# A change to a kernel

A Trainium2 kernel in raw Bass. Each change is traced through the code before it is run; then its result is given, and at the end why.

## The inputs

From the reference program:

~~~python
D_MODEL = 1024
BATCH = 1
SEQ = 2048
DEPTH = 1
DEC_BATCH = 8
DEC_SEQ = 8
PAST_LEN = 4096
PAGE_SIZE = 128
HEAD_DIM = 64
ATTN_WIDTH = D_MODEL // 2
N_HEADS = ATTN_WIDTH // HEAD_DIM
N_KV_HEADS = 2
Q_PER_KV = N_HEADS // N_KV_HEADS
KV_WIDTH = N_KV_HEADS * HEAD_DIM
N_IDX_HEADS = 4
IDX_DIM = 64
TOPK_MAX = 256
Q_BLOCK = 128
ROPE_THETA = 10000.0
SSM_WIDTH = D_MODEL - ATTN_WIDTH
SSM_GROUP = 16
N_SSM_GROUPS = SSM_WIDTH // SSM_GROUP
SSM_STATE = 64
DT_MIN = 1e-3
DT_MAX = 1e-1
D_FF = 4 * D_MODEL
RMS_EPS = 1e-6
NEG = -1e30
OFF_Q = 0
OFF_K = OFF_Q + ATTN_WIDTH
OFF_V = OFF_K + KV_WIDTH
OFF_QI = OFF_V + KV_WIDTH
OFF_KI = OFF_QI + N_IDX_HEADS * IDX_DIM
OFF_WI = OFF_KI + IDX_DIM
OFF_U = OFF_WI + N_IDX_HEADS
IN_WIDTH = OFF_U + SSM_WIDTH
kernel_name = 'hymba_dsa_s5_decoder_step'
~~~

The reference program's inputs, by name, type and shape:

~~~text
x_prompt: float32 [1, 2048, 1024]
x_sample: float32 [8, 8, 1024]
cache_k: float32 [1, 320, 128, 2, 64]
cache_v: float32 [1, 320, 128, 2, 64]
cache_kidx: float32 [1, 320, 128, 64]
state_ssm_re: float32 [1, 8, 32, 64]
state_ssm_im: float32 [1, 8, 32, 64]
page_table: int32 [8, 32]
norm_mix_pre: float32 [1, 1024]
w_in: float32 [1, 1024, 1604]
lambda_re: float32 [1, 32, 64]
lambda_im: float32 [1, 32, 64]
log_dt: float32 [1, 32]
b_re: float32 [1, 32, 64, 16]
b_im: float32 [1, 32, 64, 16]
c_re: float32 [1, 32, 16, 64]
c_im: float32 [1, 32, 16, 64]
d_skip: float32 [1, 512]
w_glu: float32 [1, 512, 512]
b_glu: float32 [1, 512]
w_out: float32 [1, 1024, 1024]
norm_mix_post: float32 [1, 1024]
norm_ffn_pre: float32 [1, 1024]
w_up: float32 [1, 1024, 4096]
w_down: float32 [1, 4096, 1024]
norm_ffn_post: float32 [1, 1024]
~~~

## The kernel

This version passes the check below. Parts that the changes do not touch are left out, as marked.

~~~python
from contextlib import ExitStack
import numpy as np
import concourse.bass as bass
from concourse import mybir
from concourse.alu_op_type import AluOpType as ALU
ACT = mybir.ActivationFunctionType
AX = mybir.AxisListType
F32 = mybir.dt.float32
F32R = mybir.dt.float32r
I32 = mybir.dt.int32
BF16 = mybir.dt.bfloat16
I8 = mybir.dt.int8
P = 128
D = 1024
KD = D // P
SEQ = 2048
NPT = SEQ // P
NT = NPT + 1
NTOK = NT * P
DECB, DECT = 8, 8
NS = DECB * DECT
PAST = 4096
PAGE = 128
NPAGE = PAST // PAGE
HD = 64
# ... lines 26 to 30 left out
G, GC, SS = 32, 16, 64
GP = G // 2
CH = 8
NCH = NTOK // CH
NCP = SEQ // CH
# ... lines 36 to 41 stand in the diff
    dve.wait_ge(step, done + 1)
    dve.tensor_tensor(tmp, y, y, ALU.mult).then_inc(step, 1)
    dve.wait_ge(step, done + 2)
    dve.tensor_tensor(tmp, tmp, mean, ALU.mult).then_inc(step, 1)
    dve.wait_ge(step, done + 3)
# ... lines 47 to 53 stand in the diff
        R = {n: sb(n, s) for n, s in (("kiT", [P, NTOK]), ("V", [P, NT, P]), ("wi", [P, NT, NIH]))}
        w_raw = sb("w_raw", [P, 2, IN_W])
        w_hi = sb("w_hi", [P, KD, IN_W], F32R)
# ... lines 57 to 89 left out
        xhi_ok, xlo_ok = sem("xhi_ok"), sem("xlo_ok")
        proj_ok, pr_ok = sem("proj_ok"), sem("pr_ok")
# ... lines 92 to 99 stand in the diff
                sp.wait_ge(ropei, 5 * t + 5)
                sp.wait_ge(ropeq, 4 * t + 4)
                m, ko, vo, io, a = (P, "k_p", "v_p", "ki_p", t * P) if t < NPT else (NS, "k_s", "v_s", "ki_s", 0)
                sp.dma_start(A[ko][a:a + m, :], qk[0:m, s, 8:10, :]).then_inc(out_ok[s], 16)
                sp.dma_start(A[io][a:a + m, :], qi[0:m, s, 4, :]).then_inc(out_ok[s], 16)
# ... lines 105 to 125 left out
            def _(sp):
# ... lines 127 to 133 left out
                for t in range(2, NT):
                    sp.wait_ge(xlo_ok, t - 1)
                    sp.wait_ge(sum_ok, t - 1)
# ... lines 137 to 143 stand in the diff
                store_tile(sp, NT - 1)
                store_keys(sp, NT - 3, NT)
                sp.wait_ge(te_ok, 4 * NT + 2)
                sp.dma_start(A["q_s_d"], q_s[:]).then_inc(stored, 16)
                sp.dma_start(A["kT_s_d"], k_s[:, 0:NS]).then_inc(stored, 16)
# ... lines 149 to 155 left out
            def _(act):
# ... lines 157 to 195 left out
                for t in range(NT):
                    if t + 1 < NT:
                        square_and_high(t + 1)
# ... lines 199 to 204 stand in the diff
                def low_part(t):
                    dve.wait_ge(xhi_ok, t + 1)
                    dve.tensor_tensor(xT_lo[:, t % 2], xT[:, t % 2], xT_hi[:, t % 2].bitcast(F32),
                                      ALU.subtract).then_inc(xlo_ok, 1)
# ... lines 209 to 213 left out
                def turned_low(t):
                    s = t % 2
                    if t >= 2:
                        dve.wait_ge(out_ok[s], 144 * (t // 2))
                    dve.wait_ge(te_ok, 4 * t + 1 if t < NT - 1 else 4 * t + 6)
# ... lines 219 to 224 stand in the diff
                    dve.tensor_scalar(w_raw[:, k % 2, :], w_raw[:, k % 2, :], gpre[:, k:k + 1], None,
                                      ALU.mult).then_inc(w_scaled, 1)
                    dve.wait_ge(w_hi_ok, k + 1)
                    dve.tensor_tensor(w_lo[:, k, :], w_raw[:, k % 2, :], w_hi[:, k, :].bitcast(F32),
                                      ALU.subtract).then_inc(w_lo_ok, 1)
                    if k == 1:
                        low_part(0)
                for t in range(NT):
# ... lines 233 to 246 left out
                    dve.tensor_copy(R["wi"][:, t, :], pr[:, s, OFF_WI:OFF_U]).then_inc(copied, 1)
                    dve.wait_ge(ropeq, 4 * t + 3)
                    if t >= 2:
                        dve.wait_ge(tr_ok, 2 * (t - 1))
                        dve.wait_ge(out_ok[s], 144 * (t // 2))
# ... lines 252 to 261 stand in the diff
                    cos = cs[:, s, None, 0:HD].to_broadcast([P, 5, HD])
                    sin = cs[:, s, None, HD:2 * HD].to_broadcast([P, 5, HD])
                    if t:
                        pool.wait_ge(ropei, 5 * t)
                    pool.tensor_tensor(t3[:], x, cos, ALU.mult).then_inc(ropei, 1)
# ... lines 267 to 275 left out
            def _(pe):
# ... lines 277 to 298 left out
                def turn(t):
# ... lines 300 to 323 left out
class Count:
    def __init__(self, eng, sem):
        self.eng, self.sem, self.n = eng, sem, 0
    def up(self, ins):
        ins.then_inc(self.sem, 1)
        self.n += 1
    def wait(self):
        self.eng.wait_ge(self.sem, self.n)
# ... lines 332 to 430 stand in the diff
                    sp.dma_start(MT[j * GC:(j + 1) * GC, :, j * GC:], KT[:, :, 0:(CH - j) * GC]).then_inc(mt_ok, 16)
# ... lines 432 to 438 stand in the diff
                    sp.dma_start(A["yt_d"][f], YT[:, 8 * f:8 * f + 8, :]).then_inc(y_st, 16)
                    sp.wait_ge(y_st, 16 * (f + 1))
                    for q in range(8):
                        sp.dma_start(zT[GC * q:GC * q + GC, f], A["yt_d"][f, :, q, :].rearrange("(l c) n -> c l n", c=GC)).then_inc(z_ld, 16)
                for i, (n0, n) in enumerate(BLOCKS):
                    k = -(-n * CH // P)
                    for f in range(4):
                        sp.wait_ge(so_ok, 4 * i + f + 1)
                        sp.dma_start(A["so_d"][4 * i:4 * i + k, :, f, :].rearrange("s p q -> p s q"),
                                     so[:, f, n0:n0 + n, :].rearrange("p n l -> p (n l)").rearrange("p (s q) -> p s q", q=P)).then_inc(so_st, 16)
                sp.wait_ge(fin_ok, 3)
                for k, name in ((0, "hp_re"), (1, "hp_im")):
                    sp.dma_start(A[name], fin_p[:, k]).then_inc(fin_st, 16)
                for k, name in ((0, "hs_re"), (1, "hs_im")):
# ... lines 453 to 473 stand in the diff
                    full[0] += 1
# ... lines 475 to 495 stand in the diff
                        if k >= 2:
                            act.wait_ge(so_ok, k - 1)
                        empty(gate[:, k % 2, 0:m], lambda b: b[:, 0:m], ACT.Sigmoid, bias=bglu[:, f:f + 1])
            @block.vector
            def _(dve):
# ... lines 501 to 556 stand in the diff
                    c.up(dve.tensor_tensor(r, r, S(X), ALU.mult))
                    tt(i, i, S(X), ALU.mult)
                for a, b in ((MAG, R8), (R8, R8), (R8, R8)):
# ... lines 560 to 598 stand in the diff
                        wr, wi = (w[:, v, k, :, AT[t]:AT[t] + P] for k in range(2))
                        c.wait()
                        c.up(dve.tensor_tensor(a, tr, wr, ALU.mult))
# ... lines 602 to 614 left out
                        c.up(dve.tensor_tensor(a, tr, wr, ALU.mult))
                        c.up(dve.tensor_tensor(b, ti, wi, ALU.mult))
# ... lines 617 to 622 stand in the diff
                        last = dve.tensor_tensor(h_i, d[:, :, 0:m], e[:, :, 0:m], ALU.add)
                        if t == 0:
                            c.up(last)
                            continue
                        last.then_inc(h_ok, 1)
                        c.up(dve.tensor_tensor(fin_p[:, 0, gs], a[:, :, m], b[:, :, m], ALU.subtract))
                        dve.tensor_tensor(fin_p[:, 1, gs], d[:, :, m], e[:, :, m], ALU.add).then_inc(fin_ok, 1)
# ... lines 630 to 637 stand in the diff
                    tt(fin_s[:, k], fin_s[:, k], x, ALU.add)
                dve.memset(sm[:, Y_, 0:1], 0.0).then_inc(fin_ok, 1)
                for i, (n0, n) in enumerate(BLOCKS):
# ... lines 641 to 646 left out
            def _(pe):
                filled = [0]
                def bank():
                    i = filled[0]
                    filled[0] += 1
# ... lines 652 to 657 stand in the diff
                        b = bank()
# ... lines 659 to 686 stand in the diff
                    for g in range(4 * q, 4 * q + 4):
                        out.append(bank()[:, 0:NALL])
                        pe.matmul(out[-1], MT[:, g, :], u8[:, g, :], start=True, stop=False)
                    pe.wait_ge(h_ok, q // 4 + 1)
# ... lines 691 to 706 left out
def blend(nc, A, ident):
    NG, NU, KQ = 4, DFF // P, 2
    ND = NU // KQ
    RING = 3
# ... lines 711 to 728 left out
        ts, out = SELECT[s], []
# ... lines 730 to 749 left out
    def feed_units(g):
        T = nt(g)
# ... lines 752 to 786 left out
    before = {u: None for u in feed}
# ... lines 788 to 891 left out
    for ts in SELECT:
# ... lines 893 to 901 left out
    for s, ts in enumerate(ATTEND):
# ... lines 903 to 925 left out
    with ExitStack() as ctx:
        KB = 1024
        SIDE = 44 * KB + 256
        MAIN = 128 * KB
# ... lines 930 to 934 left out
        ctx.enter_context(nc.sbuf_tensor("arena", [P, (SIDE + MAIN + 2048 + 64) // 4], F32))
# ... lines 936 to 941 left out
        X = [place_at(f"x_{n}", [P, KD, 512], F32R) for n in ("hi", "lo")]
        H = place_at("h", [P, 8 * 512], F32R)
        DN = place_at("dn", [P, 8 * 512], F32R)
        UP = place_at("up", [P, 4 * D], F32R)
# ... lines 946 to 948 left out
        part = place_at("part", [P, 2, 512])
# ... lines 950 to 961 left out
        trial, turn, count = place_at("trial", [P, 3], I32), place_at("turn", [P, 2], I32), place_at("count", [P, 2])
# ... lines 963 to 977 left out
        XS = [place_at(f"xs_{n}", [P, KD, NS], F32R) for n in ("hi", "lo")]
# ... lines 979 to 1005 left out
        o2, aTs = place_at("o2", [P, 2, HD]), place_at("aTs", [P, 4, P])
        assert at[0] <= base + MAIN, at[0] - base
        acc = lambda i: acc4[:, i, :] if i < 4 else accs[:]
        up = lambda c: (UP[:, (c % 2) * D:(c % 2) * D + D], UP[:, (2 + c % 2) * D:(3 + c % 2) * D])
# ... lines 1010 to 1041 left out
        sem = lambda n: ctx.enter_context(nc.semaphore(n + "_b"))
# ... lines 1043 to 1056 left out
        x2_st, y_st = [sem(f"x2_st{i}_") for i in range(5)], [sem(f"y_st{i}_") for i in range(5)]
# ... lines 1058 to 1071 left out
        wait = lambda eng, s, v: eng.wait_ge(s, v) if v > 0 else None
# ... lines 1073 to 1107 left out
        with nc.Block() as block:
            @block.sync
            def _(sp):
# ... lines 1111 to 1137 left out
                def feed_part(u):
# ... lines 1139 to 1166 left out
                    if kind == "E" and is_last(u):
                        sp.wait_ge(ring_full, all_down(g, ND - 1))
                        for i in tiles_of(g):
                            dst = UP[:, i * D:(i + 1) * D].bitcast(F32) if i < 4 else xs[:]
# ... lines 1171 to 1173 left out
                    if kind == "E" and u[3] == 4:
# ... lines 1175 to 1177 left out
                        dst, src = (A["y_p"][t * P:(t + 1) * P, :], acc(i)) if t < NPT else (A["y_s"], acc(i)[0:NS, :])
# ... lines 1179 to 1283 left out
                def bank(key):
                    n = bank_no[key]
                    if n >= RING:
                        engine, v = freed_by[n - RING]
                        pe.wait_ge(free[engine], v)
                    return ring[n % RING]
# ... lines 1290 to 1499 left out
            def _(act):
# ... lines 1501 to 1522 left out
                def behind(u):
# ... lines 1524 to 1531 left out
                    elif kind == "N":
                        g, i = u[1:]
                        for b in range(2):
                            act.wait_ge(ring_full, full_at((*u, b)))
                            x = ring[bank_no[*u, b] % RING][:].rearrange("p (a q) -> p a q", a=4)
                            dst = X[0][:, 4 * b:4 * b + 4, i * P:(i + 1) * P] if i < 4 else XS[0][:, 4 * b:4 * b + 4, :]
# ... lines 1538 to 1545 left out
                    elif kind == "D":
                        g, m, r = u[1:]
                        for h, i in down_banks(g)[2 * r:2 * r + 2]:
# ... lines 1549 to 1552 left out
                            if m == 0:
                                dst = acc(i)[:, 512 * h:512 * h + 512]
                            else:
                                dst = part[:, add_no[key] % 2, :]
# ... lines 1557 to 1682 left out
            def _(pool):
# ... lines 1684 to 1696 left out
                def add(u):
                    g, m, r = u[1:]
                    for h, i in down_banks(g)[2 * r:2 * r + 2]:
# ... lines 1700 to 1704 left out
                        dst = acc(i)[:, 512 * h:512 * h + 512]
# ... lines 1706 to 1767 left out
            def _(dve):
# ... lines 1769 to 1780 left out
                def behind(u):
# ... lines 1782 to 1792 left out
                    elif u[0] == "D":
                        g, m, r = u[1:]
                        for h, i in down_banks(g)[2 * r:2 * r + 2]:
# ... lines 1796 to 1799 left out
                            dst, x = acc(i)[:, 512 * h:512 * h + 512], ring[bank_no[key] % RING]
# ... lines 1801 to 1848 left out
                def settle(k, t, b):
# ... lines 1850 to 1860 left out
                    ins = dve.scalar_tensor_tensor(out=trial[:, new], in0=trial[:, now], scalar=as_int(flip), in1=turn[:, k:k + 1],
# ... lines 1862 to 2043 left out
def hybrid_layer(nc, A):
    A = dict(A)
    A["u_d"] = nc.dram_tensor("u_d", (NTOK, G * GC), F32).ap()
    for n in ("qh_d", "ql_d"):
        A[n] = nc.dram_tensor(n, (NT, P, 4, P), F32).ap()
    for n in ("kh_d", "kl_d"):
        A[n] = nc.dram_tensor(n, (P, NTOK), F32).ap()
    A["q_s_d"] = nc.dram_tensor("q_s_d", (P, 4, P), F32).ap()
    A["kT_s_d"] = nc.dram_tensor("kT_s_d", (P, NS), F32).ap()
    qi_d = nc.dram_tensor("qi_d", (NT, P, 2 * P), F32).ap()
# ... lines 2054 to 2056 left out
    A["kidx_d"] = nc.dram_tensor("kidx_d", (PAST // 1024, P, DECB, 512), F32).ap()
    for n, shape in (("kiT", (P, NTOK)), ("V", (P, NT, P)), ("wi_all", (P, NT, NIH))):
        A[n + "_d"] = nc.dram_tensor(n + "_d", shape, F32).ap()
    A["yt_d"] = nc.dram_tensor("yt_d", (4, P, 8, NCP + 2 * DECB), F32).ap()
# ... lines 2061 to 2075 stand in the diff
         "hs_re": (P, GP, DECB), "hs_im": (P, GP, DECB)}
def _layout(a):
    f = np.float32
# ... lines 2079 to 2096 left out
    return {
# ... lines 2098 to 2114 left out
        "g_post": np.tile(a["norm_mix_post"][0], (P, 1)), "g_ffn": np.tile(a["norm_ffn_post"][0], (P, 1)),
        "g_ffn_pre": np.tile(a["norm_ffn_pre"][0], (P, 1)),
# ... lines 2117 to 2133 left out
~~~

## The check

Each version is built for the chip and then run in the instruction-level simulator with its race detector on. The run must end, and the outputs must be finite and agree with the reference within bounds. A version can fail by a data race, a semaphore race, a deadlock, NaN or inf, wrong values, a read of memory that it has not written, or a refusal by the build. The simulator fills memory that was never written with NaN and refuses most reads of bytes that still belong to an earlier tile.

## Change 1, to the kernel above

~~~diff
--- before.py
+++ after.py
@@ -36,6 +36,10 @@
 NCU = NCP + DECB
 DFF = 4096
 EPS = 1e-6
+PI2_HI = 6.28125
+PI2_LO = float(2 * np.pi - PI2_HI)
+ROUND = 1.5 * 2.0 ** 23
+DT, MAG, TH, K1, K2, RS, RC, SIN, COS, AR, AI, DEN, CR, CI, X, Y_, W_, R8, PR, PI_, NAI = range(21)
 NEG = -1e30
 def inverse_root(dve, y, mean, root, tmp, step, done):
     dve.reciprocal(y, root).then_inc(step, 1)
@@ -47,7 +51,7 @@
     dve.tensor_scalar(tmp, tmp, -0.5, 1.5, ALU.mult, ALU.add).then_inc(step, 1)
     dve.wait_ge(step, done + 4)
     return dve.tensor_tensor(y, y, tmp, ALU.mult)
-def project_inputs(nc, A, ident, out_ok, stored):
+def project_inputs(nc, A, ident, out_ok, stored, par):
     with ExitStack() as ctx:
         sb = lambda n, s, d=F32: ctx.enter_context(nc.sbuf_tensor(n + "_sb1", s, d))
         sem = lambda n: ctx.enter_context(nc.semaphore(n))
@@ -92,8 +96,9 @@
         ropeq, ropei = sem("ropeq"), sem("ropei")
         tr_ok, te_ok = sem("tr_ok"), sem("te_ok")
         copied, turned_lo = sem("copied"), sem("turned_lo")
+        dt_ok, angles_ok, trig_ok, par_own = (sem(x) for x in ("dt_ok", "angles_ok", "trig_ok", "par_own"))
         spent = [*w_ld, w_scaled, w_hi_ok, w_lo_ok, g_ld, *x_ld, sum_ok, rs_mid, rs_ok, mean_ok, root_ok, xhi_ok, xlo_ok,
-                 proj_ok, pr_ok, ropeq, ropei, tr_ok, te_ok, copied, turned_lo]
+                 proj_ok, pr_ok, ropeq, ropei, tr_ok, te_ok, copied, turned_lo, dt_ok, angles_ok, trig_ok, par_own]
         with nc.Block() as block:
             def store_tile(sp, t):
                 s = t % 2
@@ -137,7 +142,13 @@
                     sp.wait_ge(ropeq, 4 * (t - 1))
                     sp.wait_ge(ropei, 5 * (t - 1))
                     load_tile(sp, t)
+                    if t == 2:
+                        for name in par.NAMES:
+                            sp.dma_start(par.tile[name][:], A[name]).then_inc(par.ld, 16)
+                        sp.dma_start(par.pages[:], A["page_table"]).then_inc(par.pages_ld, 16)
                     store_tile(sp, t - 2)
+                    if t >= 4:
+                        par.gather_keys(sp, range(6 * (t - 4), min(6 * (t - 3), 2 * NPAGE)), par.keys_sp)
                     if t == NT - 2:
                         store_keys(sp, 0, NT - 3)
                 store_tile(sp, NT - 2)
@@ -199,6 +210,14 @@
                     evacuate(t)
                     if t:
                         keep_transposes(t - 1)
+                    if t == 4:
+                        act.wait_ge(par.ld, 16 * len(par.NAMES))
+                        act.activation(par.S(DT), par.tile["log_dt"][:], ACT.Exp).then_inc(dt_ok, 1)
+                    elif t == 6:
+                        act.wait_ge(angles_ok, 1)
+                        act.activation(par.S(MAG), par.S(X), ACT.Exp).then_inc(trig_ok, 1)
+                        act.activation(par.S(SIN), par.S(RS), ACT.Sin).then_inc(trig_ok, 1)
+                        act.activation(par.S(COS), par.S(RC), ACT.Sin).then_inc(trig_ok, 1)
                 keep_transposes(NT - 1)
             @block.vector
             def _(dve):
@@ -219,6 +238,46 @@
                     dve.tensor_tensor(ql[:, s], pt[0][:], qh[:, s].bitcast(F32), ALU.subtract).then_inc(turned_lo, 1)
                     dve.wait_ge(te_ok, 4 * t + 4)
                     dve.tensor_tensor(kl[:, s], pt[1][:, 0, :], kh[:, s].bitcast(F32), ALU.subtract).then_inc(turned_lo, 1)
+                c = Count(dve, par_own)
+                S, lamr, lami = par.S, par.tile["lam_re"], par.tile["lam_im"]
+                tt = lambda o, a, b, op: c.step(dve.tensor_tensor(o, a, b, op))
+                ts = lambda o, a, s1, s2, o1, o2: c.step(dve.tensor_scalar(o, a, s1, s2, o1, o2))
+                def angles():
+                    dve.wait_ge(dt_ok, 1)
+                    dve.wait_ge(par.ld, 16 * len(par.NAMES))
+                    c.up(dve.tensor_tensor(S(X), lamr[:], S(DT), ALU.mult))
+                    tt(S(TH), lami[:], S(DT), ALU.mult)
+                    for k, r, turn in ((K1, RS, 0.0), (K2, RC, 0.25)):
+                        ts(S(k), S(TH), 1.0 / (2 * np.pi), turn, ALU.mult, ALU.add)
+                        c.step(dve.tensor_scalar(S(k), S(k), ROUND, None, ALU.add))
+                        c.step(dve.tensor_scalar(S(k), S(k), ROUND, None, ALU.subtract))
+                        for part in (PI2_HI, PI2_LO):
+                            c.step(dve.scalar_tensor_tensor(out=S(r), in0=S(k), scalar=-part, in1=S(TH if part == PI2_HI else r),
+                                                            op0=ALU.mult, op1=ALU.add))
+                        c.step(dve.tensor_scalar(S(r), S(r), turn * 2 * np.pi, None, ALU.add))
+                        ins = dve.tensor_scalar(S(r), S(r), 3.1415925, -3.1415925, ALU.min, ALU.max)
+                        if k == K2:
+                            ins.then_inc(angles_ok, 1)
+                        else:
+                            c.step(ins)
+                def coefficients():
+                    dve.wait_ge(trig_ok, 3)
+                    c.up(dve.tensor_tensor(S(AR), S(MAG), S(COS), ALU.mult))
+                    c.up(dve.tensor_tensor(S(AI), S(MAG), S(SIN), ALU.mult))
+                    c.up(dve.tensor_tensor(S(X), lamr[:], lamr[:], ALU.mult))
+                    tt(S(Y_), lami[:], lami[:], ALU.mult)
+                    c.up(dve.tensor_scalar(S(NAI), S(AI), -1.0, None, ALU.mult))
+                    tt(S(X), S(X), S(Y_), ALU.add)
+                    c.up(dve.reciprocal(S(DEN), S(X)))
+                    c.step(dve.tensor_scalar(S(W_), S(AR), -1.0, None, ALU.add))
+                    c.up(dve.tensor_tensor(S(X), S(W_), lamr[:], ALU.mult))
+                    tt(S(Y_), S(AI), lami[:], ALU.mult)
+                    tt(S(X), S(X), S(Y_), ALU.add)
+                    tt(S(CR), S(X), S(DEN), ALU.mult)
+                    c.up(dve.tensor_tensor(S(X), S(AI), lamr[:], ALU.mult))
+                    tt(S(Y_), S(W_), lami[:], ALU.mult)
+                    tt(S(X), S(X), S(Y_), ALU.subtract)
+                    tt(S(CI), S(X), S(DEN), ALU.mult)
                 dve.wait_ge(g_ld, 16)
                 for k in range(KD):
                     dve.wait_ge(w_ld[k % 2], 16 * (k // 2 + 1))
@@ -252,10 +311,16 @@
                     dve.tensor_tensor(qk[:, s], t1[:], t2[:], ALU.add).then_inc(ropeq, 1)
                     if t:
                         turned_low(t - 1)
+                    if t == 5:
+                        angles()
+                    elif t == 7:
+                        coefficients()
                 turned_low(NT - 1)
             @block.gpsimd
             def _(pool):
                 for t in range(NT):
+                    if t >= 4:
+                        par.gather_keys(pool, range(4 * NPAGE + 5 * (t - 4), min(4 * NPAGE + 5 * (t - 3), 6 * NPAGE)), par.keys_pool)
                     s = t % 2
                     pool.wait_ge(pr_ok, 4 * t + 3)
                     x = pr[:, s, OFF_QI:OFF_WI].rearrange("p (h d) -> p h d", d=HD)
@@ -332,99 +397,93 @@
     def step(self, ins):
         self.up(ins)
         self.wait()
-def complex_product(dve, c, o_r, o_i, a_r, a_i, b_r, b_i, x, y):
-    c.up(dve.tensor_tensor(x, a_r, b_r, ALU.mult))
-    c.up(dve.tensor_tensor(y, a_i, b_i, ALU.mult))
+def complex_product(eng, c, o_r, o_i, a_r, a_i, b_r, b_i, x):
+    c.up(eng.tensor_tensor(x[0], a_r, b_r, ALU.mult))
+    c.up(eng.tensor_tensor(x[1], a_i, b_i, ALU.mult))
+    c.up(eng.tensor_tensor(x[2], a_r, b_i, ALU.mult))
+    c.up(eng.tensor_tensor(x[3], a_i, b_r, ALU.mult))
     c.wait()
-    c.step(dve.tensor_tensor(y, x, y, ALU.subtract))
-    c.step(dve.tensor_tensor(x, a_r, b_i, ALU.mult))
-    c.step(dve.tensor_tensor(o_i, a_i, b_r, ALU.mult))
-    c.up(dve.tensor_tensor(o_i, o_i, x, ALU.add))
-    c.up(dve.tensor_copy(o_r, y))
+    c.up(eng.tensor_tensor(o_r, x[0], x[1], ALU.subtract))
+    c.up(eng.tensor_tensor(o_i, x[2], x[3], ALU.add))
     c.wait()
-def state_space(nc, A, ident, fin_st, keys_pool):
-    PI2_HI = 6.28125
-    PI2_LO = float(2 * np.pi - PI2_HI)
-    ROUND = 1.5 * 2.0 ** 23
+class Parameters:
+    NAMES = ("lam_re", "lam_im", "log_dt", "b_re", "b_im", "c_re", "c_im", "d_skip")
+    def __init__(self, nc, A, ctx, room):
+        sb = lambda n, s, d=F32: room.enter_context(nc.sbuf_tensor(n + "_par", s, d))
+        shapes = ([P, GP],) * 3 + ([P, GP, GC],) * 4 + ([GC, G],)
+        self.A, self.tile = A, {n: sb(n, s) for n, s in zip(self.NAMES, shapes)}
+        self.sm, self.pages = sb("sm", [P, 21, GP]), sb("pages", [1, DECB * NPAGE], I32)
+        self.ld, self.pages_ld, self.keys_sp, self.keys_pool = (
+            ctx.enter_context(nc.semaphore(n)) for n in ("par_ld", "pages_ld", "keys_sp", "keys_pool"))
+    def S(self, i):
+        return self.sm[:, i, :]
+    def gather_keys(self, eng, numbers, got):
+        A = self.A
+        for n in numbers:
+            if n == numbers[0]:
+                eng.wait_ge(self.pages_ld, 16)
+            b, p = divmod(n, NPAGE)
+            part, q = divmod(p, NPAGE // 2)
+            r = eng.value_load(self.pages[0:1, n:n + 1], min_val=0, max_val=A["kidxT_pages"].shape[0] - 1)
+            eng.dma_start(A["kidx_d"][q // 4, HD * part:HD * part + HD, b, (q % 4) * PAGE:(q % 4 + 1) * PAGE],
+                          A["kidxT_pages"][bass.ds(r, 1)].rearrange("o d t -> (o d) t")).then_inc(got, 16)
+def state_space(nc, A, ident, fin_st, par):
     NSC = 2 * DECB
     CT, AT = (P, P, NSC), (0, P, 2 * P)
     NALL = 2 * P + NSC
     HG = GP // 2
     BLOCKS = ((0, 64), (64, 64), (128, 64), (192, 64), (256, NSC))
-    U8, W, Y, GL = 16, 40, 72, 104
+    BT_END, W0_END, KT_END, Y, GL = 32, 48, 56, 72, 104
     with ExitStack() as ctx:
         sb = lambda n, s, d=F32: ctx.enter_context(nc.sbuf_tensor(n + "_sb2", s, d))
         sem = lambda n: ctx.enter_context(nc.semaphore(n))
-        lamr, lami, ldt = sb("lamr", [P, GP]), sb("lami", [P, GP]), sb("ldt", [P, GP])
-        br, bi = sb("br", [P, GP, GC]), sb("bi", [P, GP, GC])
-        dsk = sb("dsk", [GC, G])
+        br, bi, cr, ci, dsk = (par.tile[n] for n in ("b_re", "b_im", "c_re", "c_im", "d_skip"))
         bglu = sb("bglu", [P, 4])
         wglu = sb("wglu", [P, 4, 512])
-        Tr, Ti = sb("Tr", [P, GP, P]), sb("Ti", [P, GP, P])
+        T = sb("T", [P, 2, GP, P])
+        Tr, Ti = T[:, 0], T[:, 1]
         MT = sb("MT", [P, G, CH * GC])
         CAr, CAi = sb("CAr", [P, GP, CH + 1, GC]), sb("CAi", [P, GP, CH + 1, GC])
         mix = sb("mix", [P, 4 * CH * NALL])
         u8 = sb("u8", [P, G, NALL])
         w = sb("w", [P, 2, 2, HG, NALL])
         H = sb("H", [P, 2, GP, NALL])
-        sm = sb("sm", [P, 20, GP])
-        pages = sb("pages", [1, DECB * NPAGE], I32)
+        sm, S = par.sm, par.S
         fin_p, fin_s = sb("fin_p", [P, 2, GP]), sb("fin_s", [P, 2, GP, DECB])
         flat = lambda z: z.rearrange("p g n -> p (g n)")
-        U = [flat(MT[:]).rearrange("p (j c) -> p j c", j=CH), flat(H[:, 1])[:, 0:CH * 512].rearrange("p (j c) -> p j c", j=CH)]
-        Ur = mix[:, 0:4096]
+        wf = w[:].rearrange("p a b g n -> p (a b g n)")
+        U = [z.rearrange("p (j c) -> p j c", j=CH) for z in (flat(MT[:]), flat(H[:, 1])[:, 0:4096], mix[:, 4096:8192])]
+        Ur = [wf[:, 0:4096], wf[:, 4096:8192], T[:].rearrange("p k g n -> p (k g n)")]
+        BA = mix[:, 0:4096]
         BTr, BTi = (mix[:, 4096 + 2048 * k:6144 + 2048 * k].rearrange("p (g n) -> p g n", g=GP) for k in range(2))
-        BAr, BAi = (Ur[:, 2048 * k:2048 * k + 2048].rearrange("p (g j c) -> p g j c", g=GP, c=GC) for k in range(2))
-        Urv = Ur.rearrange("p (g j c) -> p g j c", g=G, c=GC)
-        Urj = Ur.rearrange("p (g m) -> p g m", g=G)
-        tmp = Ur.rearrange("p (b g n) -> p b g n", b=4, g=HG)
+        BAr, BAi = (BA[:, 2048 * k:2048 * k + 2048].rearrange("p (g j c) -> p g j c", g=GP, c=GC) for k in range(2))
+        tmp = BA.rearrange("p (b g n) -> p b g n", b=4, g=HG)
         zT = mix[:].rearrange("p (f l n) -> p f l n", f=4, l=CH)
         YT = w[:].rearrange("p a b g n -> p (a b g) n")
         so = flat(u8[:]).rearrange("p (f n l) -> p f n l", f=4, l=CH)
         KT = flat(H[:, 0])[0:GC, 0:G * P].rearrange("p (g m) -> p g m", g=G)
-        x_of, y_of = (lambda m: u8[:, 0:GP, 0:m]), (lambda m: u8[:, GP:G, 0:m])
-        eyed = flat(u8[:])[0:GC, 0:G * GC].rearrange("p (g c) -> p g c", g=G)
-        gate = flat(Tr[:])[:, 0:1024].rearrange("p (s n) -> p s n", s=2)
+        room = lambda k, a, m: [flat(H[:, k])[:, a + GP * m * i:a + GP * m * (i + 1)].rearrange("p (g n) -> p g n", g=GP) for i in range(4)]
+        eyed = mix[0:GC, 8192:8192 + G * GC].rearrange("p (g c) -> p g c", g=G)
+        gate = flat(Tr)[:, 0:1024].rearrange("p (s n) -> p s n", s=2)
         ps = [ctx.enter_context(nc.psum_tensor(f"ps{j}", [P, 512], F32)) for j in range(8)]
         ld, u_ld, h0_ld = sem("ld"), [sem("u_ld0"), sem("u_ld1"), sem("u_ld2")], sem("h0_ld")
         bank_full, bank_free = sem("bank_full"), sem("bank_free")
-        dt_ok, decay_in, angles_ok, decay_ok, trig_ok = (sem(x) for x in ("dt_ok", "decay_in", "angles_ok", "decay_ok", "trig_ok"))
         ba_ok, ca_ok, mt_zero, kt_ok, mt_ok = (sem(x) for x in ("ba_ok", "ca_ok", "mt_zero", "kt_ok", "mt_ok"))
-        tab_ok, ur_ok, h_ok, y_st, z_ld = sem("tab_ok"), sem("ur_ok"), sem("h_ok"), sem("y_st"), sem("z_ld")
+        ur_ok, h_ok, y_st, z_ld = sem("ur_ok"), sem("h_ok"), sem("y_st"), sem("z_ld")
         so_ok, so_st, fin_ok = (sem(x) for x in ("so_ok", "so_st", "fin_ok"))
-        dve_own, pages_ld, keys_sp = sem("dve_own"), sem("pages_ld"), sem("keys_sp")
-        spent = [ld, *u_ld, h0_ld, bank_full, bank_free, dt_ok, decay_in, angles_ok, decay_ok, trig_ok, ba_ok, ca_ok, mt_zero, kt_ok, mt_ok,
-                 tab_ok, ur_ok, h_ok, y_st, z_ld, so_ok, so_st, fin_ok, dve_own, pages_ld, keys_sp]
-        NLD = 10
-        DT, MAG, TH, K1, K2, RS, RC, SIN, COS, AR, AI, DEN, CR, CI, X, Y_, W_, R8, PR, PI_ = range(20)
-        S = lambda i: sm[:, i, :]
+        dve_own, pool_own = sem("dve_own"), sem("pool_own")
+        spent = [ld, *u_ld, h0_ld, bank_full, bank_free, ba_ok, ca_ok, mt_zero, kt_ok, mt_ok, ur_ok, h_ok, y_st, z_ld, so_ok, so_st, fin_ok,
+                 dve_own, pool_own]
         half = lambda g: slice((g % 2) * SS, (g % 2) * SS + SS)
         of_bank = lambda q: slice(8 * (q % 4) + q // 4, 8 * (q % 4) + 8, 2)
         with nc.Block() as block:
-            def gather_keys(eng, bs, got):
-                for b in bs:
-                    for p in range(NPAGE):
-                        part, q = divmod(p, NPAGE // 2)
-                        r = eng.value_load(pages[0:1, b * NPAGE + p:b * NPAGE + p + 1], min_val=0, max_val=A["kidxT_pages"].shape[0] - 1)
-                        eng.dma_start(A["kidx_d"][q // 4, HD * part:HD * part + HD, b, (q % 4) * PAGE:(q % 4 + 1) * PAGE],
-                                      A["kidxT_pages"][bass.ds(r, 1)].rearrange("o d t -> (o d) t")).then_inc(got, 16)
             @block.sync
             def _(sp):
-                def load_inputs(t):
-                    n = CT[t]
-                    sp.dma_start(U[t % 2][0:n], A["u_d"][AT[t] * CH:(AT[t] + n) * CH, :].rearrange("(n j) c -> n j c", j=CH)).then_inc(u_ld[t], 16)
-                for dst, name in ((lamr, "lam_re"), (lami, "lam_im"), (ldt, "log_dt"), (br, "b_re"), (bi, "b_im"),
-                                  (dsk, "d_skip"), (bglu, "b_glu"), (wglu, "w_glu")):
-                    sp.dma_start(dst[:], A[name]).then_inc(ld, 16)
-                sp.dma_start(CAr[:, :, 0, :], A["c_re"]).then_inc(ld, 16)
-                sp.dma_start(CAi[:, :, 0, :], A["c_im"]).then_inc(ld, 16)
-                sp.dma_start(pages[:], A["page_table"]).then_inc(pages_ld, 16)
-                load_inputs(0)
-                load_inputs(1)
-                sp.wait_ge(pages_ld, 16)
-                gather_keys(sp, (0, 1), keys_sp)
-                sp.wait_ge(ur_ok, 1)
-                load_inputs(2)
+                for t, n in enumerate(CT):
+                    sp.dma_start(U[t][0:n], A["u_d"][AT[t] * CH:(AT[t] + n) * CH, :].rearrange("(n j) c -> n j c", j=CH)).then_inc(u_ld[t], 16)
+                sp.dma_start(bglu[:], A["b_glu"]).then_inc(ld, 16)
+                sp.dma_start(wglu[:], A["w_glu"]).then_inc(ld, 16)
+                par.gather_keys(sp, range(2 * NPAGE, 3 * NPAGE), par.keys_sp)
                 sp.wait_ge(kt_ok, 1)
                 sp.wait_ge(mt_zero, 1)
                 for j in range(CH):
@@ -432,7 +491,7 @@
                 sp.wait_ge(mt_ok, 16 * CH)
                 for k, name in ((0, "h0_re"), (1, "h0_im")):
                     sp.dma_start(H[:, k, :, 2 * P:NALL], A[name]).then_inc(h0_ld, 16)
-                gather_keys(sp, (2, 3), keys_sp)
+                par.gather_keys(sp, range(3 * NPAGE, 4 * NPAGE), par.keys_sp)
                 sp.wait_ge(fin_ok, 2)
                 for f in range(4):
                     sp.wait_ge(bank_free, Y + 8 * f + 8)
@@ -453,21 +512,21 @@
                     sp.dma_start(A[name], fin_s[:, k]).then_inc(fin_st, 16)
                 sp.wait_ge(fin_st, 64)
                 sp.wait_ge(so_st, 16 * 4 * len(BLOCKS))
-                sp.wait_ge(keys_sp, 16 * 4 * NPAGE)
+                sp.wait_ge(par.keys_sp, 16 * 4 * NPAGE)
             @block.gpsimd
             def _(pool):
-                pool.wait_ge(pages_ld, 16)
-                gather_keys(pool, (4, 5, 6, 7), keys_pool)
-                pool.wait_ge(keys_pool, 16 * 4 * NPAGE)
+                c = Count(pool, pool_own)
+                c.up(pool.tensor_copy(CAr[:, :, 0, :], cr[:]))
+                c.step(pool.tensor_scalar(CAi[:, :, 0, :], ci[:], -1.0, None, ALU.mult))
+                bc = lambda i: sm[:, i, :, None].to_broadcast([P, GP, GC])
+                for l in range(1, CH + 1):
+                    complex_product(pool, c, CAr[:, :, l, :], CAi[:, :, l, :], CAr[:, :, l - 1, :], CAi[:, :, l - 1, :],
+                                    bc(AR), bc(NAI), room(0, 0, GC))
+                pool.memset(sm[:, TH, 0:1], 0.0).then_inc(ca_ok, 1)
+                par.gather_keys(pool, range(6 * NPAGE, 8 * NPAGE), par.keys_pool)
+                pool.wait_ge(par.keys_pool, 16 * 4 * NPAGE)
             @block.scalar
             def _(act):
-                act.wait_ge(ld, 16 * NLD)
-                act.activation(S(DT), ldt[:], ACT.Exp).then_inc(dt_ok, 1)
-                act.wait_ge(decay_in, 1)
-                act.activation(S(MAG), S(X), ACT.Exp).then_inc(decay_ok, 1)
-                act.wait_ge(angles_ok, 1)
-                act.activation(S(SIN), S(RS), ACT.Sin).then_inc(trig_ok, 1)
-                act.activation(S(COS), S(RC), ACT.Sin).then_inc(trig_ok, 1)
                 full = [0]
                 def empty(out, fn, func=ACT.Copy, **kw):
                     i = full[0]
@@ -475,21 +534,27 @@
                     act.wait_ge(bank_full, i + 1)
                     act.activation(out, fn(ps[i % 8]), func, **kw).then_inc(bank_free, 1)
                 four = lambda n: lambda b: b[:, :].rearrange("p (g m) -> p g m", g=4)[:, :, 0:n]
+                for t, n in enumerate(CT):
+                    act.wait_ge(u_ld[t], 16)
+                    act.activation(Ur[t][0:n].rearrange("p (g j c) -> p j g c", g=G, c=GC), U[t][0:n].rearrange("p j (g c) -> p j g c", c=GC),
+                                   ACT.Copy).then_inc(ur_ok, 1)
+                for t, n in enumerate(CT):
+                    for q in range(8):
+                        empty(u8[:, 4 * q:4 * q + 4, AT[t]:AT[t] + n], four(n))
                 for BT in (BTr, BTi):
                     for q in range(4):
                         empty(BT[:, 4 * q:4 * q + 4, :], four(P))
-                for q in range(8):
-                    empty(KT[:, of_bank(q), :], lambda b: b[0:GC, :].rearrange("p (g m) -> p g m", g=4))
-                act.wait_ge(tab_ok, 1)
-                for t, n in enumerate(CT):
-                    for q in range(8):
-                        empty(u8[:, 4 * q:4 * q + 4, AT[t]:AT[t] + n], four(n))
-                for j in range(GP):
-                    for k in range(2):
-                        empty(w[:, j // HG, k, j % HG, :], lambda b: b[:, 0:NALL])
+                for v in range(2):
+                    for j in range(HG):
+                        for k in range(2):
+                            empty(w[:, v, k, j, :], lambda b: b[:, 0:NALL])
+                    if v == 0:
+                        for q in range(8):
+                            empty(KT[:, of_bank(q), :], lambda b: b[0:GC, :].rearrange("p (g m) -> p g m", g=4))
                 for g in range(G):
                     act.wait_ge(h_ok, g // (2 * HG) + 1)
                     empty(YT[:, g, :], lambda b: b[:, 0:NALL], ACT.Gelu_apprx_tanh)
+                act.wait_ge(ld, 32)
                 for i, (n0, n) in enumerate(BLOCKS):
                     for f in range(4):
                         k, m = 4 * i + f, n * CH
@@ -501,56 +566,19 @@
                 c = Count(dve, dve_own)
                 tt = lambda o, a, b, op: c.step(dve.tensor_tensor(o, a, b, op))
                 ts = lambda o, a, s1, s2, o1, o2: c.step(dve.tensor_scalar(o, a, s1, s2, o1, o2))
-                dve.wait_ge(dt_ok, 1)
-                dve.wait_ge(ld, 16 * NLD)
-                dve.tensor_tensor(S(X), lamr[:], S(DT), ALU.mult).then_inc(decay_in, 1)
-                tt(S(TH), lami[:], S(DT), ALU.mult)
-                for k, r, turn in ((K1, RS, 0.0), (K2, RC, 0.25)):
-                    ts(S(k), S(TH), 1.0 / (2 * np.pi), turn, ALU.mult, ALU.add)
-                    c.step(dve.tensor_scalar(S(k), S(k), ROUND, None, ALU.add))
-                    c.step(dve.tensor_scalar(S(k), S(k), ROUND, None, ALU.subtract))
-                    for part in (PI2_HI, PI2_LO):
-                        c.step(dve.scalar_tensor_tensor(out=S(r), in0=S(k), scalar=-part, in1=S(TH if part == PI2_HI else r),
-                                                        op0=ALU.mult, op1=ALU.add))
-                    c.step(dve.tensor_scalar(S(r), S(r), turn * 2 * np.pi, None, ALU.add))
-                    ins = dve.tensor_scalar(S(r), S(r), 3.1415925, -3.1415925, ALU.min, ALU.max)
-                    if k == K2:
-                        ins.then_inc(angles_ok, 1)
-                    else:
-                        c.step(ins)
-                dve.wait_ge(decay_ok, 1)
-                dve.wait_ge(trig_ok, 2)
-                tt(S(AR), S(MAG), S(COS), ALU.mult)
-                tt(S(AI), S(MAG), S(SIN), ALU.mult)
-                tt(S(X), lamr[:], lamr[:], ALU.mult)
-                tt(S(Y_), lami[:], lami[:], ALU.mult)
-                tt(S(X), S(X), S(Y_), ALU.add)
-                c.step(dve.reciprocal(S(DEN), S(X)))
-                c.step(dve.tensor_scalar(S(W_), S(AR), -1.0, None, ALU.add))
-                tt(S(X), S(W_), lamr[:], ALU.mult)
-                tt(S(Y_), S(AI), lami[:], ALU.mult)
-                tt(S(X), S(X), S(Y_), ALU.add)
-                tt(S(CR), S(X), S(DEN), ALU.mult)
-                tt(S(X), S(AI), lamr[:], ALU.mult)
-                tt(S(Y_), S(W_), lami[:], ALU.mult)
-                tt(S(X), S(X), S(Y_), ALU.subtract)
-                tt(S(CI), S(X), S(DEN), ALU.mult)
                 bc = lambda i: sm[:, i, :, None].to_broadcast([P, GP, GC])
-                x16, y16 = x_of(GC), y_of(GC)
-                complex_product(dve, c, BAr[:, :, CH - 1, :], BAi[:, :, CH - 1, :], br[:], bi[:], bc(CR), bc(CI), x16, y16)
+                x16 = room(0, 1024, GC)
+                complex_product(dve, c, BAr[:, :, CH - 1, :], BAi[:, :, CH - 1, :], br[:], bi[:], bc(CR), bc(CI), x16)
                 for j in range(CH - 2, -1, -1):
                     complex_product(dve, c, BAr[:, :, j, :], BAi[:, :, j, :], BAr[:, :, j + 1, :], BAi[:, :, j + 1, :],
-                                    bc(AR), bc(AI), x16, y16)
-                dve.tensor_scalar(S(W_), S(AI), -1.0, None, ALU.mult).then_inc(ba_ok, 1)
+                                    bc(AR), bc(AI), x16)
+                dve.memset(sm[:, Y_, 0:1], 0.0).then_inc(ba_ok, 1)
                 dve.wait_ge(ba_ok, 1)
-                c.step(dve.tensor_scalar(CAi[:, :, 0, :], CAi[:, :, 0, :], -1.0, None, ALU.mult))
-                for l in range(1, CH + 1):
-                    complex_product(dve, c, CAr[:, :, l, :], CAi[:, :, l, :], CAr[:, :, l - 1, :], CAi[:, :, l - 1, :],
-                                    bc(AR), bc(W_), x16, y16)
-                dve.memset(sm[:, Y_, 0:1], 0.0).then_inc(ca_ok, 1)
-                dve.wait_ge(ca_ok, 1)
+                tt(eyed, ident[0:GC, None, 0:GC].to_broadcast([GC, G, GC]), dsk[:, :, None].to_broadcast([GC, G, GC]), ALU.mult)
+                dve.wait_ge(ur_ok, 1)
+                dve.memset(MT[:], 0.0).then_inc(mt_zero, 1)
                 def unit(r, i):
-                    tt(S(X), r, r, ALU.mult)
+                    c.up(dve.tensor_tensor(S(X), r, r, ALU.mult))
                     tt(S(Y_), i, i, ALU.mult)
                     tt(S(X), S(X), S(Y_), ALU.add)
                     ts(S(X), S(X), -0.5, 1.5, ALU.mult, ALU.add)
@@ -560,39 +588,27 @@
                     tt(S(R8), S(a), S(a), ALU.mult)
                 for n in range(3):
                     a_r, a_i = (COS, SIN) if n == 0 else (PR, PI_)
-                    complex_product(dve, c, S(PR), S(PI_), S(a_r), S(a_i), S(a_r), S(a_i), S(K1), S(K2))
+                    complex_product(dve, c, S(PR), S(PI_), S(a_r), S(a_i), S(a_r), S(a_i), [S(z) for z in (K1, K2, RS, RC)])
                     unit(S(PR), S(PI_))
+                dve.wait_ge(bank_full, 24)
                 c.up(dve.tensor_copy(Tr[:, :, 0], S(PR)))
                 c.step(dve.tensor_copy(Ti[:, :, 0], S(PI_)))
+                dve.wait_ge(ur_ok, 2)
                 m = 1
                 while m < P:
                     if m > 1:
                         unit(Tr[:, :, m - 1], Ti[:, :, m - 1])
                     b_r, b_i = (z[:, :, m - 1:m].to_broadcast([P, GP, m]) for z in (Tr, Ti))
-                    complex_product(dve, c, Tr[:, :, m:2 * m], Ti[:, :, m:2 * m], Tr[:, :, 0:m], Ti[:, :, 0:m], b_r, b_i,
-                                    x_of(m), y_of(m))
+                    complex_product(dve, c, Tr[:, :, m:2 * m], Ti[:, :, m:2 * m], Tr[:, :, 0:m], Ti[:, :, 0:m], b_r, b_i, room(1, 0, m))
                     m *= 2
-                tt(S(AR), S(R8), S(PR), ALU.mult)
-                tt(S(AI), S(R8), S(PI_), ALU.mult)
-                dve.wait_ge(bank_free, U8)
-                tt(eyed, ident[0:GC, None, 0:GC].to_broadcast([GC, G, GC]), dsk[:, :, None].to_broadcast([GC, G, GC]), ALU.mult)
+                c.up(dve.tensor_tensor(S(DEN), S(R8), S(PR), ALU.mult))
+                tt(S(W_), S(R8), S(PI_), ALU.mult)
+                dve.wait_ge(bank_free, KT_END)
                 dve.tensor_tensor(KT[:, :, 0:GC], KT[:, :, 0:GC], eyed, ALU.add).then_inc(kt_ok, 1)
-                dve.wait_ge(kt_ok, 1)
-                dve.memset(sm[:, X, 0:1], 0.0).then_inc(tab_ok, 1)
-                for t, n in enumerate(CT):
-                    dve.wait_ge(u_ld[t], 16)
-                    dve.wait_ge(bank_full, U8 + 8 * t)
-                    dve.tensor_copy(Urv[0:n], U[t % 2][0:n].rearrange("p j (g c) -> p g j c", c=GC)).then_inc(ur_ok, 1)
-                dve.wait_ge(ur_ok, 3)
-                dve.memset(MT[:], 0.0).then_inc(mt_zero, 1)
                 a, b, d, e = (tmp[:, k] for k in range(4))
-                dve.wait_ge(bank_full, W)
-                dve.wait_ge(mt_ok, 16 * CH)
-                dve.wait_ge(h0_ld, 32)
-                c.up(dve.memset(H[:, :, :, 0:1], 0.0))
                 for v in range(2):
                     gs = slice(HG * v, HG * v + HG)
-                    dve.wait_ge(bank_free, W + 16 * (v + 1))
+                    dve.wait_ge(bank_free, Y if v else W0_END)
                     tr, ti = Tr[:, gs, :], Ti[:, gs, :]
                     c.up(dve.tensor_copy(fin_s[:, :, gs], w[:, v, :, :, 2 * P:2 * P + DECB]))
                     for t in range(2):
@@ -617,6 +633,11 @@
                         c.up(dve.tensor_tensor(d, tr, wi, ALU.mult))
                         c.up(dve.tensor_tensor(e, ti, wr, ALU.mult))
                         c.wait()
+                        if (v, t) == (0, 0):
+                            dve.wait_ge(mt_ok, 16 * CH)
+                            c.up(dve.memset(H[:, :, :, 0:1], 0.0))
+                        elif (v, t) == (0, 1):
+                            dve.wait_ge(h0_ld, 32)
                         m = P if t == 0 else P - 1
                         h_r, h_i = (H[:, k, gs, AT[t] + 1:AT[t] + 1 + m] for k in range(2))
                         c.up(dve.tensor_tensor(h_r, a[:, :, 0:m], b[:, :, 0:m], ALU.subtract))
@@ -630,8 +651,8 @@
                         dve.wait_ge(fin_ok, v + 1)
                 b8 = lambda i: sm[:, i, :, None].to_broadcast([P, GP, DECB])
                 h0r, h0i = (H[:, k, :, 2 * P:2 * P + DECB] for k in range(2))
-                x, y = (flat(Ti[:])[:, GP * DECB * k:GP * DECB * (k + 1)].rearrange("p (g n) -> p g n", g=GP) for k in range(2))
-                for k, (p, q, op) in enumerate(((AR, AI, ALU.subtract), (AI, AR, ALU.add))):
+                x, y = (flat(Ti)[:, GP * DECB * k:GP * DECB * (k + 1)].rearrange("p (g n) -> p g n", g=GP) for k in range(2))
+                for k, (p, q, op) in enumerate(((DEN, W_, ALU.subtract), (W_, DEN, ALU.add))):
                     c.up(dve.tensor_tensor(x, h0r, b8(p), ALU.mult))
                     tt(y, h0i, b8(q), ALU.mult)
                     tt(x, x, y, op)
@@ -652,6 +673,14 @@
                     if i >= 8:
                         pe.wait_ge(bank_free, i - 7)
                     return ps[i % 8]
+                for t, n in enumerate(CT):
+                    pe.wait_ge(ur_ok, t + 1)
+                    for q in range(8):
+                        b = bank()
+                        for g in range(4):
+                            z = P * (4 * q + g)
+                            mm = pe.transpose(b[:, g * P:g * P + n], Ur[t][0:n, z:z + P], ident[0:n, 0:n])
+                        mm.then_inc(bank_full, 1)
                 pe.wait_ge(ba_ok, 1)
                 for BA in (BAr, BAi):
                     for q in range(4):
@@ -659,28 +688,23 @@
                         for g in range(4):
                             mm = pe.transpose(b[:, g * P:(g + 1) * P], BA[:, 4 * q + g].rearrange("p j c -> p (j c)"), ident[:])
                         mm.then_inc(bank_full, 1)
-                pe.wait_ge(ca_ok, 1)
-                for q in range(8):
-                    b = bank()
-                    for i, g in enumerate(range(*of_bank(q).indices(G))):
-                        for k, (BA, CA) in enumerate(((BAr, CAr), (BAi, CAi))):
-                            mm = pe.matmul(b[0:GC, i * P:(i + 1) * P], BA[half(g), g // 2, CH - 1, :],
-                                           CA[half(g), g // 2, 0:CH, :], start=k == 0, stop=k == 1)
-                    mm.then_inc(bank_full, 1)
-                for t, n in enumerate(CT):
-                    pe.wait_ge(ur_ok, t + 1)
-                    for q in range(8):
-                        b = bank()
-                        for g in range(4):
-                            mm = pe.transpose(b[:, g * P:g * P + n], Urj[0:n, 4 * q + g, :], ident[0:n, 0:n])
-                        mm.then_inc(bank_full, 1)
-                pe.wait_ge(bank_free, W)
-                for j in range(GP):
-                    for BT in (BTr, BTi):
-                        b = bank()
-                        for g in (2 * j, 2 * j + 1):
-                            mm = pe.matmul(b[half(g), 0:NALL], BT[:, j, half(g)], u8[:, g, :], start=True, stop=True)
-                        mm.then_inc(bank_full, 1)
+                pe.wait_ge(bank_free, BT_END)
+                for v in range(2):
+                    for j in range(HG * v, HG * v + HG):
+                        for BT in (BTr, BTi):
+                            b = bank()
+                            for g in (2 * j, 2 * j + 1):
+                                mm = pe.matmul(b[half(g), 0:NALL], BT[:, j, half(g)], u8[:, g, :], start=True, stop=True)
+                            mm.then_inc(bank_full, 1)
+                    if v == 0:
+                        pe.wait_ge(ca_ok, 1)
+                        for q in range(8):
+                            b = bank()
+                            for i, g in enumerate(range(*of_bank(q).indices(G))):
+                                for k, (BA, CA) in enumerate(((BAr, CAr), (BAi, CAi))):
+                                    mm = pe.matmul(b[0:GC, i * P:(i + 1) * P], BA[half(g), g // 2, CH - 1, :],
+                                                   CA[half(g), g // 2, 0:CH, :], start=k == 0, stop=k == 1)
+                            mm.then_inc(bank_full, 1)
                 pe.wait_ge(mt_ok, 16 * CH)
                 for q in range(G // 4):
                     out = []
@@ -2061,15 +2085,17 @@
     A["qi_s_d"] = nc.dram_tensor("qi_s_d", (NS, NIH + 2, HD), F32).ap()
     with ExitStack() as ctx:
         ident = ctx.enter_context(nc.sbuf_tensor("ident_sb", [P, P], F32))
-        ident_ld, stored, fin_st, keys_pool, *out_ok = (ctx.enter_context(nc.semaphore(n)) for n in ("ident_ld", "stored", "fin_st", "keys_pool", "out_ok0", "out_ok1"))
+        ident_ld, stored, fin_st, *out_ok = (ctx.enter_context(nc.semaphore(n)) for n in ("ident_ld", "stored", "fin_st", "out_ok0", "out_ok1"))
         with nc.Block() as block:
             @block.sync
             def _(sp):
                 sp.dma_start(ident[:], A["ident"]).then_inc(ident_ld, 16)
                 sp.wait_ge(ident_ld, 16)
-        project_inputs(nc, {**A, "qi_d": qi_d}, ident, out_ok, stored)
-        A["qi_d"] = qi_d.rearrange("t p (a q) -> t p a q", a=2)
-        state_space(nc, A, ident, fin_st, keys_pool)
+        with ExitStack() as room:
+            par = Parameters(nc, A, ctx, room)
+            project_inputs(nc, {**A, "qi_d": qi_d}, ident, out_ok, stored, par)
+            A["qi_d"] = qi_d.rearrange("t p (a q) -> t p a q", a=2)
+            state_space(nc, A, ident, fin_st, par)
         blend(nc, A, ident)
 _OUTS = {"y_p": (SEQ, D), "y_s": (NS, D), "k_p": (SEQ, NKV * HD), "v_p": (SEQ, NKV * HD), "ki_p": (SEQ, HD),
          "hp_re": (P, GP), "hp_im": (P, GP), "k_s": (NS, NKV * HD), "v_s": (NS, NKV * HD), "ki_s": (NS, HD),
~~~

### Trace

1. The hunks, in order.
- Constants: the sm row names and PI2/ROUND move to module level, with new row NAI = 20.
- project_inputs: takes `par`, adds dt_ok, angles_ok, trig_ok and par_own; sp loads the parameters and pages at t = 2 and gathers keys from t = 4.
- Its act does Exp and Sin at t = 4 and 6; dve does angles() at t = 5 and coefficients() at t = 7; pool gathers keys.
- complex_product gets four temporaries. The Parameters class is new.
- state_space: T, U, Ur, BA, room and eyed are placed anew; sm has 21 rows; `ld` now counts only bglu and wglu.
- sp, pool, act, dve and pe are reordered, with marks 32, 48, 56, 72 and 104.
- hybrid_layer allocates `par` around both stages.

2. Are the gathered pages complete? On sp, t = 4 gives 0..5, t = 9 gives 30..35, t = 14 gives 60..63, and t = 15, 16 are empty: 64. State_space adds 64..95 and 96..127, total 128, so keys_sp = 2048 = 16*4*32. On pool, t = 4 gives 128..132, t = 16 gives 188..191: 64. State_space adds 192..255, so keys_pool also reaches 2048. Each nonempty gather waits for pages_ld 16, and an empty range never reaches `numbers[0]`.

3. Are the early parameters ordered? par.ld is eight loads, 128, and act (t = 4) and dve (t = 5) both wait for it. DT passes through dt_ok. X is written with `c.up`, and the following `tt(S(TH)...)` waits on the whole count, so angles_ok covers X, RS and RC. coefficients() waits trig_ok 3 before rewriting X. AR and AI are covered by the step on Y_ before NAI reads AI. CR and CI each follow a step on X, with DEN completed by the step on W_. The formulas match the removed ones.

4. Can this stall? dve at t = 5 needs act at t = 4, and dve at t = 7 needs act at t = 6, which needs angles_ok from t = 5. Neither printed wait asks for a later dve tile. The evacuation bodies are left out, so only the printed edges are judged; they form no cycle.

5. Space in state_space, bytes per partition: MT 16384, T 16384, CAr and CAi 18432, mix, u8, w and H 4*34816 = 139264, wglu 8192, bglu 16, fin_p 128, fin_s 1024, ident 512. Parameters: 192 + 4096 + 128 + 1344 + 1024 = 6784. The sum is 207120, below about 212,800 (about 208 KiB) by about 5,700. The project_inputs total cannot be formed, since its allocations are left out.

6. Do the new input buffers collide? U[0] is MT, U[1] is H[:,1][0:4096], U[2] is mix[4096:8192]. Ur[0] and Ur[1] are wf[0:8192] of 8704, and Ur[2] is all 4096 elements of T. dve clears MT after ur_ok 1, when act has read U[0]. It writes T after `dve.wait_ge(bank_full, 24)`, the 24 input transposes. It uses room(1, 0, m) after ur_ok 2; m = 64 takes 4096 of 4352. BT overwrites U[2] only after PE transposes that follow ur_ok 3. Each is closed by its quoted wait.

7. The bank sequence on PE is 24 input transposes, 8 BT (32), 16 for w[0] (48), 8 KT (56), 16 for w[1] (72), then 32 outputs (104). act empties in the same order: 24, 8, 16, 8, 16, 32. `pe.wait_ge(bank_free, BT_END)` covers u8 and BT. Bank 8 waits bank_free 1, bank 48 waits 41, bank 104 waits 97. The constants agree.

8. Pool now computes CA. Its operands are SBUF, and every complex_product waits on pool_own, as the Trainium skill's page on the GPSIMD engine asks where ordering matters. Temporaries are H[0] elements 0..1023 for pool and 1024..2047 for dve. KT lands there only after PE waited ba_ok and ca_ok. Pool's marker writes TH, which dve no longer reads. PE reads CA after ca_ok.

9. tmp overlaps BA. dve passes bank_free 56 first, so the transposes and KT matmuls that read BA are complete. Eyed occupies mix 8192..8703, exactly to the end. `dve.wait_ge(mt_ok, 16 * CH)` stands before H is written over KT, and h0_ld 32 stands before h_ok can be raised. The new split of these waits is sound.

10. What went away with the removed prologue? Formerly wglu and bglu were among ten loads, and both act and dve waited `ld, 16 * NLD` at the start. PE's first wait was ba_ok, raised by dve after that wait, so every PE read of wglu was ordered behind its load. Now ba_ok rests on par.ld, from the earlier stage. The only printed wait on the new ld is `act.wait_ge(ld, 32)`, after the 32 YT evacuations.

11. Does PE get wglu through another route? The first gate bank is number 104 and waits bank_free 97; bank 111 waits 104. Those 104 increments all precede act's ld wait, so act does not pass the order on for the first eight gate banks. ur_ok comes from u_ld. h_ok comes from dve, which waits on no ld. mt_ok, h0_ld and z_ld are separate DMA semaphores, and sp never waits ld before issuing z loads.

12. Could queue order on sp do it, the wglu DMA being issued long before the z loads? The Trainium skill's page on DMA states that completion is not FIFO per issuing engine, and that a later k = 1 DMA's semaphore reaching 16 says nothing about an earlier k = 16 DMA's other 15 engines. So a later DMA on fewer engines than the wglu load may prove nothing about its other engines, although the load would normally have landed.

13. PE's gate lines are left out. The diff leaves them unchanged, so they cannot use NLD, whose definition is gone. Whether they wait on ld with another expression is not shown; before the change none was needed. The printed wait on ld puts no ordering between the wglu DMA write and the first PE read.

14. Everything else closes: counts, bank marks, aliases and space. The remaining fault is likely a lost order on wglu. It would be met as an unordered DMA write and PE read rather than as bad data, since the transfer is early. Doubt remains from the unseen gate lines and from how the detector treats one queue. The forecast is a data race.

Verdict before the run: it fails with a data race (chance of passing: 42 in 100).

### Result

The version passed the check.

## Why change 1 passed

A near version failed with a data race:

~~~text
RaceCondition: Single-core race (core 0)
WRITE(sm_par) without proper synchronization with prior op READ(sm_par) which is Pool instruction #203, but this WRITE is only synchronized with Pool instructions through #154.
Prior Instruction I-6575 :  PL TensorTensor out=[dt.float32@H_sb2_set+768:[[8704, 128], [1, 256]]] in=[dt.float32@CAi_sb2_set+112:[[2304, 128], [144, 16], [1, 16]], dt.float32@sm_par_set+144:[[336, 128], [1, 16], [0, 16]]] op=AluOpType.mult  update:S[pool_own]++1
[cut]
~~~

From that version to this one:

~~~diff
--- before.py
+++ after.py
@@ -602,6 +602,6 @@
                     complex_product(dve, c, Tr[:, :, m:2 * m], Ti[:, :, m:2 * m], Tr[:, :, 0:m], Ti[:, :, 0:m], b_r, b_i, room(1, 0, m))
                     m *= 2
-                c.up(dve.tensor_tensor(S(AR), S(R8), S(PR), ALU.mult))
-                tt(S(AI), S(R8), S(PI_), ALU.mult)
+                c.up(dve.tensor_tensor(S(DEN), S(R8), S(PR), ALU.mult))
+                tt(S(W_), S(R8), S(PI_), ALU.mult)
                 dve.wait_ge(bank_free, KT_END)
                 dve.tensor_tensor(KT[:, :, 0:GC], KT[:, :, 0:GC], eyed, ALU.add).then_inc(kt_ok, 1)
@@ -653,5 +653,5 @@
                 h0r, h0i = (H[:, k, :, 2 * P:2 * P + DECB] for k in range(2))
                 x, y = (flat(Ti)[:, GP * DECB * k:GP * DECB * (k + 1)].rearrange("p (g n) -> p g n", g=GP) for k in range(2))
-                for k, (p, q, op) in enumerate(((AR, AI, ALU.subtract), (AI, AR, ALU.add))):
+                for k, (p, q, op) in enumerate(((DEN, W_, ALU.subtract), (W_, DEN, ALU.add))):
                     c.up(dve.tensor_tensor(x, h0r, b8(p), ALU.mult))
                     tt(y, h0i, b8(q), ALU.mult)
~~~

The change moves the C·A powers to `pool`, whose products read `bc(AR), bc(NAI)` from the shared `sm` while `dve` builds other tables. The easiest break is reuse of a row that Pool still reads. The near version broke there: `dve` wrote `S(AR)` and `S(AI)` before `dve.wait_ge(bank_free, KT_END)`.

The message ties to those lines. Offset 144 in `sm_par` is row 9 at 16 elements a row, which is AR. The output at `H_sb2` +768 is the fourth temporary of `room(0, 0, GC)`, so the op is `x[3] = a_i * b_r`. The earlier waits of `dve` (`ba_ok`, `ur_ok`, `bank_full` 24) rest on nothing that Pool does in this block. The message does not print the write, but of the lines that differ only the one to `S(AR)` writes row 9.

The passing version writes `S(DEN)` and `S(W_)`. Their last earlier readers are on `dve` itself, in `coefficients()`, and each is followed by a counted wait. Pool reads neither row, so AR and NAI stay unchanged. The later state product reads the same pair, `((DEN, W_, ALU.subtract), (W_, DEN, ALU.add))`, so the values agree.

The rule is from the message: a write must be ordered behind another engine's earlier read. In the old code `dve` did both, with counted waits between.

The trace in hindsight. No step visited `c.up(dve.tensor_tensor(S(DEN), S(R8), S(PR), ALU.mult))` and the line after it. Step 8 looked at Pool's H temporaries, its TH marker and PE's reads, but did not list the `sm` rows Pool reads. Listing `bc(AR), bc(NAI)` against every `dve` write before `bank_free` 56 would have shown both the danger and why DEN and W_ avoid it. Step 14's "Everything else closes" therefore claimed more than had been checked.

Steps 10 to 14 turned an order for `wglu` that the trace had not found into a race forecast. Step 13 admits that the gate lines are not shown, yet sets against them only that no wait was needed before, which does not show that none is there. Whether the gate lines wait on `ld` for `wglu` is, from the printed lines, only an open question. The run reports no race on it, and does not show whether a wait or the checker's treatment of one queue is the reason. The DMA page's warning that completion is not FIFO per issuing engine still stands for the chip; not run there.

The space total, page counts and bank marks recount correctly.

To carry over. When a computation moves to another engine, list every row of shared scratch it reads and check each later write to those rows on the old engine, since that engine's own counter no longer covers the reads. An order that cannot be found in printed lines is an open question, not a finding.
